# Context-pass scheduling: PE filler matmuls, earlier context key/value splits, later decay tables, reordered retention evacuations and spread token loads

A Trainium2 kernel in raw Bass, reviewed for correctness before it was run.

## The reference

~~~python
import jax, jax.numpy as jnp
from jax import lax
import numpy as np
D_MODEL = 1024
BATCH = 1
SEQ = 1024
DEPTH = 2
GRID_W = 64
CTX_LEN = 256
HEAD_DIM = 64
EPS = 1e-6
NEG_INF = -1e30
A_HEADS = 8
A_KV_HEADS = 2
A_GROUP = A_HEADS // A_KV_HEADS
A_WINDOW = 128
A_BLOCK = 128
A_WIDTH = A_HEADS * HEAD_DIM
A_KV_WIDTH = A_KV_HEADS * HEAD_DIM
ROPE_BASE = 10000.0
B_GROUPS = 4
B_WIDTH = B_GROUPS * HEAD_DIM
CONV_W = 3
R_HEADS = 4
R_WIDTH = R_HEADS * HEAD_DIM
R_CHUNK = 128
F_GROUPS = 4
F_WIDTH = F_GROUPS * HEAD_DIM
N_BRANCH = 4
IN_NAMES = ("a_q", "a_k", "a_v", "a_z", "b_u", "b_b", "b_c", "b_z", "r_q", "r_k", "r_v", "r_z", "f_u", "f_z", "merge")
IN_SIZES = (A_WIDTH, A_KV_WIDTH, A_KV_WIDTH, A_WIDTH, B_WIDTH, B_WIDTH, B_WIDTH, B_WIDTH,
            R_WIDTH, R_WIDTH, R_WIDTH, R_WIDTH, F_WIDTH, F_WIDTH, N_BRANCH * D_MODEL)
IN_WIDTH = sum(IN_SIZES)
CTX_KV_NAMES = ("a_k", "a_v", "r_k", "r_v")
kernel_name = "hybrid_gated_branch_diffusion_trunk"
def _rmsnorm(x, g):
    xf = x.astype(jnp.float32)
    y = xf * lax.rsqrt(jnp.mean(xf * xf, axis=-1, keepdims=True) + EPS)
    return (y * g.astype(jnp.float32)).astype(x.dtype)
def _head_norm(y):
    mu = jnp.mean(y, axis=-1, keepdims=True)
    var = jnp.mean(jnp.square(y - mu), axis=-1, keepdims=True)
    return (y - mu) * lax.rsqrt(var + EPS)
def _in_proj(h, w_in, names):
    offs = np.cumsum((0,) + IN_SIZES)
    sel = [i for i, nm in enumerate(IN_NAMES) if nm in names]
    if len(sel) == len(IN_NAMES):
        w = w_in
    else:
        w = jnp.concatenate([w_in[:, int(offs[i]):int(offs[i + 1])] for i in sel], axis=1)
    p = h @ w
    sizes = [IN_SIZES[i] for i in sel]
    parts = jnp.split(p, [int(s) for s in np.cumsum(sizes)[:-1]], axis=-1)
    return {IN_NAMES[i]: part for i, part in zip(sel, parts)}
def _split_heads(t, h):
    b, n, _ = t.shape
    return t.reshape(b, n, h, HEAD_DIM)
def _axial_rope(n):
    rows = n // GRID_W
    row = jnp.broadcast_to(jnp.arange(rows)[:, None], (rows, GRID_W)).reshape(-1).astype(jnp.float32)
    col = jnp.broadcast_to(jnp.arange(GRID_W)[None, :], (rows, GRID_W)).reshape(-1).astype(jnp.float32)
    half = HEAD_DIM // 2
    inv = ROPE_BASE ** (-jnp.arange(0, half, 2, dtype=jnp.float32) / half)
    ang = jnp.stack([row[:, None] * inv, col[:, None] * inv], axis=1)
    return jnp.cos(ang), jnp.sin(ang)
def _apply_rope(t, cos, sin):
    b, n, h, d = t.shape
    t = t.reshape(b, n, h, 2, 2, d // 4)
    t1, t2 = t[..., 0, :], t[..., 1, :]
    c = cos[None, :, None].astype(t.dtype)
    s = sin[None, :, None].astype(t.dtype)
    out = jnp.stack([t1 * c - t2 * s, t2 * c + t1 * s], axis=-2)
    return out.reshape(b, n, h, d)
def _window_attention(q, k, v, kc, vc, sink):
    b, s, h, d = q.shape
    nb = s // A_BLOCK
    scale = d ** -0.5
    qb = q.reshape(b, nb, A_BLOCK, A_KV_HEADS, A_GROUP, d)
    pad = ((0, 0), (A_BLOCK, A_BLOCK), (0, 0), (0, 0))
    kp = jnp.pad(k, pad).reshape(b, nb + 2, A_BLOCK, A_KV_HEADS, d)
    vp = jnp.pad(v, pad).reshape(b, nb + 2, A_BLOCK, A_KV_HEADS, d)
    kb = jnp.concatenate([kp[:, :-2], kp[:, 1:-1], kp[:, 2:]], axis=2)
    vb = jnp.concatenate([vp[:, :-2], vp[:, 1:-1], vp[:, 2:]], axis=2)
    s_loc = jnp.einsum("bnqkgd,bnjkd->bnkgqj", qb, kb).astype(jnp.float32) * scale
    blk = jnp.arange(nb)[:, None] * A_BLOCK
    qpos = blk + jnp.arange(A_BLOCK)[None, :]
    kpos = blk - A_BLOCK + jnp.arange(3 * A_BLOCK)[None, :]
    valid = ((jnp.abs(qpos[:, :, None] - kpos[:, None, :]) <= A_WINDOW)
             & (kpos[:, None, :] >= 0) & (kpos[:, None, :] < s))
    s_loc = jnp.where(valid[None, :, None, None], s_loc, NEG_INF)
    s_ctx = jnp.einsum("bnqkgd,bjkd->bnkgqj", qb, kc).astype(jnp.float32) * scale
    sink_l = jnp.broadcast_to(sink.reshape(A_KV_HEADS, A_GROUP)[:, :, None, None].astype(jnp.float32),
                              s_loc.shape[:-1] + (1,))
    p = jax.nn.softmax(jnp.concatenate([s_loc, s_ctx, sink_l], axis=-1), axis=-1)
    nloc = 3 * A_BLOCK
    nctx = kc.shape[1]
    o = (jnp.einsum("bnkgqj,bnjkd->bnqkgd", p[..., :nloc].astype(v.dtype), vb)
         + jnp.einsum("bnkgqj,bjkd->bnqkgd", p[..., nloc:nloc + nctx].astype(v.dtype), vc))
    return o.reshape(b, s, h * d)
def _context_attention(qc, kc, vc, sink):
    b, L, h, d = qc.shape
    qg = qc.reshape(b, L, A_KV_HEADS, A_GROUP, d)
    sc = jnp.einsum("bqkgd,bjkd->bkgqj", qg, kc).astype(jnp.float32) * (d ** -0.5)
    sink_l = jnp.broadcast_to(sink.reshape(A_KV_HEADS, A_GROUP)[:, :, None, None].astype(jnp.float32),
                              sc.shape[:-1] + (1,))
    p = jax.nn.softmax(jnp.concatenate([sc, sink_l], axis=-1), axis=-1)
    o = jnp.einsum("bkgqj,bjkd->bqkgd", p[..., :L].astype(vc.dtype), vc)
    return o.reshape(b, L, h * d)
def _short_conv(u, w, bias):
    up = jnp.pad(u, ((0, 0), (1, 1), (0, 0)))
    return up[:, :-2] * w[0] + up[:, 1:-1] * w[1] + up[:, 2:] * w[2] + bias
def _retention_states(k, v, lg, r0):
    b, h, n, d = k.shape
    nc = n // R_CHUNK
    idx = jnp.arange(R_CHUNK, dtype=jnp.float32)
    kc_ = k.reshape(b, h, nc, R_CHUNK, d)
    vc_ = v.reshape(b, h, nc, R_CHUNK, d)
    zeta = jnp.exp(lg[:, None] * (R_CHUNK - 1 - idx))
    incr = jnp.einsum("bhncd,bhnce->nbhde", kc_ * zeta[None, :, None, :, None], vc_)
    g_chunk = jnp.exp(lg * R_CHUNK)[None, :, None, None]
    def step(r, u):
        return g_chunk * r + u, r
    r_fin, r_prev = lax.scan(step, r0, incr)
    return r_prev, r_fin
def _retention_outputs(q, k, v, lg, r_prev):
    b, h, n, d = q.shape
    nc = n // R_CHUNK
    idx = jnp.arange(R_CHUNK, dtype=jnp.float32)
    q_ = q.reshape(b, h, nc, R_CHUNK, d)
    k_ = k.reshape(b, h, nc, R_CHUNK, d)
    v_ = v.reshape(b, h, nc, R_CHUNK, d)
    diff = idx[:, None] - idx[None, :]
    decay = jnp.where(diff >= 0, jnp.exp(lg[:, None, None] * jnp.maximum(diff, 0.0)), 0.0)
    sc = jnp.einsum("bhncd,bhnmd->bhncm", q_, k_) * decay[None, :, None]
    inner = jnp.einsum("bhncm,bhnme->bhnce", sc, v_)
    xi = jnp.exp(lg[:, None] * (idx + 1.0))
    cross = jnp.einsum("bhncd,nbhde->bhnce", q_ * xi[None, :, None, :, None], r_prev)
    return (inner + cross).reshape(b, h, n, d)
def _bidir_retention(q, k, v, qc, kc, vc, log_gamma):
    b, h, _, d = q.shape
    r0 = jnp.zeros((b, h, d, d), jnp.float32)
    y, yc = 0.0, 0.0
    for direction in range(2):
        lg = log_gamma[direction]
        fl = (lambda t: jnp.flip(t, axis=2)) if direction == 1 else (lambda t: t)
        prev_c, state_c = _retention_states(fl(kc), fl(vc), lg, r0)
        prev_x, _ = _retention_states(fl(k), fl(v), lg, state_c)
        y = y + fl(_retention_outputs(fl(q), fl(k), fl(v), lg, prev_x))
        if qc is not None:
            yc = yc + fl(_retention_outputs(fl(qc), fl(kc), fl(vc), lg, prev_c))
    y = _head_norm(y)
    yc = _head_norm(yc) if qc is not None else None
    return y, yc
def _fourier(u):
    b, n, _ = u.shape
    ug = u.reshape(b, n, F_GROUPS, HEAD_DIM).astype(jnp.float32)
    y = jnp.fft.fft2(ug, axes=(1, 3), norm="ortho").real
    return y.reshape(b, n, F_WIDTH).astype(u.dtype)
def _merge(ys, zs, merge_logits, w_os, w_out):
    b, n, _ = merge_logits.shape
    gates = jax.nn.sigmoid(merge_logits.reshape(b, n, N_BRANCH, D_MODEL))
    total = 0.0
    for i in range(N_BRANCH):
        total = total + gates[:, :, i] * ((ys[i] * jax.nn.silu(zs[i])) @ w_os[i])
    return total @ w_out
def _to_heads_first(t):
    return jnp.transpose(t, (0, 2, 1, 3)).astype(jnp.float32)
def _from_heads_first(t, dtype):
    b, h, n, d = t.shape
    return jnp.transpose(t, (0, 2, 1, 3)).reshape(b, n, h * d).astype(dtype)
def _layer(x, xc, mod_x, mod_c, cos, sin, g_pre, g_post, w_in, sink, conv_w, conv_b,
           ret_decay, w_o_attn, w_o_conv, w_o_ret, w_o_fourier, w_out, update_ctx):
    shift_x, scale_x, gate_x = jnp.split(mod_x, 3, axis=-1)
    shift_c, scale_c, gate_c = jnp.split(mod_c, 3, axis=-1)
    hx = _rmsnorm(x, g_pre) * (1.0 + scale_x) + shift_x
    hc = _rmsnorm(xc, g_pre) * (1.0 + scale_c) + shift_c
    px = _in_proj(hx, w_in, IN_NAMES)
    pc = _in_proj(hc, w_in, IN_NAMES if update_ctx else CTX_KV_NAMES)
    w_os = (w_o_attn, w_o_conv, w_o_ret, w_o_fourier)
    k_scale = HEAD_DIM ** -0.5
    q_a = _apply_rope(_split_heads(px["a_q"], A_HEADS), cos, sin)
    k_a = _apply_rope(_split_heads(px["a_k"], A_KV_HEADS), cos, sin)
    v_a = _split_heads(px["a_v"], A_KV_HEADS)
    k_ac = _split_heads(pc["a_k"], A_KV_HEADS)
    v_ac = _split_heads(pc["a_v"], A_KV_HEADS)
    y_a = _window_attention(q_a, k_a, v_a, k_ac, v_ac, sink)
    y_b = px["b_b"] * _short_conv(px["b_c"] * px["b_u"], conv_w, conv_b)
    log_gamma = jax.nn.log_sigmoid(ret_decay.astype(jnp.float32))
    q_r = _to_heads_first(_apply_rope(_split_heads(px["r_q"], R_HEADS), cos, sin))
    k_r = _to_heads_first(_apply_rope(_split_heads(px["r_k"], R_HEADS), cos, sin)) * k_scale
    v_r = _to_heads_first(_split_heads(px["r_v"], R_HEADS))
    k_rc = _to_heads_first(_split_heads(pc["r_k"], R_HEADS)) * k_scale
    v_rc = _to_heads_first(_split_heads(pc["r_v"], R_HEADS))
    q_rc = _to_heads_first(_split_heads(pc["r_q"], R_HEADS)) if update_ctx else None
    y_r, y_rc = _bidir_retention(q_r, k_r, v_r, q_rc, k_rc, v_rc, log_gamma)
    y_r = _from_heads_first(y_r, x.dtype)
    y_f = _fourier(px["f_u"])
    y = _merge((y_a, y_b, y_r, y_f), (px["a_z"], px["b_z"], px["r_z"], px["f_z"]), px["merge"], w_os, w_out)
    x_new = x + gate_x * _rmsnorm(y, g_post)
    if not update_ctx:
        return x_new, xc
    yc_a = _context_attention(_split_heads(pc["a_q"], A_HEADS), k_ac, v_ac, sink)
    yc_b = pc["b_b"] * _short_conv(pc["b_c"] * pc["b_u"], conv_w, conv_b)
    yc_r = _from_heads_first(y_rc, xc.dtype)
    yc_f = _fourier(pc["f_u"])
    yc = _merge((yc_a, yc_b, yc_r, yc_f), (pc["a_z"], pc["b_z"], pc["r_z"], pc["f_z"]), pc["merge"], w_os, w_out)
    xc_new = xc + gate_c * _rmsnorm(yc, g_post)
    return x_new, xc_new
def setup_inputs(seed: int = 0) -> dict:
    key = jax.random.key(seed)
    ks = jax.random.split(key, 18)
    f32 = jnp.float32
    def nrm(k, shape, scale):
        return jax.random.normal(k, shape, f32) * scale
    decay_base = jnp.log(2.0 ** (5.0 + jnp.arange(R_HEADS, dtype=f32)) - 1.0)
    return {
        "x": nrm(ks[0], (BATCH, SEQ, D_MODEL), 1.0),
        "c": nrm(ks[1], (BATCH, D_MODEL), 1.0),
        "ctx": nrm(ks[2], (BATCH, CTX_LEN, D_MODEL), 1.0),
        "c_ctx": nrm(ks[3], (D_MODEL,), 1.0),
        "w_ada": nrm(ks[4], (DEPTH, D_MODEL, 3 * D_MODEL), 0.5 * D_MODEL ** -0.5),
        "b_ada": nrm(ks[5], (DEPTH, 3 * D_MODEL), 0.02),
        "norm_pre": 1.0 + nrm(ks[6], (DEPTH, D_MODEL), 0.05),
        "norm_post": 1.0 + nrm(ks[7], (DEPTH, D_MODEL), 0.05),
        "w_in": nrm(ks[8], (DEPTH, D_MODEL, IN_WIDTH), D_MODEL ** -0.5),
        "attn_sink": nrm(ks[9], (DEPTH, A_HEADS), 0.5),
        "conv_w": nrm(ks[10], (DEPTH, CONV_W, B_WIDTH), CONV_W ** -0.5),
        "conv_b": nrm(ks[11], (DEPTH, B_WIDTH), 0.02),
        "ret_decay": decay_base + nrm(ks[12], (DEPTH, 2, R_HEADS), 0.1),
        "w_o_attn": nrm(ks[13], (DEPTH, A_WIDTH, D_MODEL), A_WIDTH ** -0.5),
        "w_o_conv": nrm(ks[14], (DEPTH, B_WIDTH, D_MODEL), B_WIDTH ** -0.5),
        "w_o_ret": nrm(ks[15], (DEPTH, R_WIDTH, D_MODEL), R_WIDTH ** -0.5),
        "w_o_fourier": nrm(ks[16], (DEPTH, F_WIDTH, D_MODEL), F_WIDTH ** -0.5),
        "w_out": nrm(ks[17], (DEPTH, D_MODEL, D_MODEL), D_MODEL ** -0.5),
    }
def reference(x, c, ctx, c_ctx, w_ada, b_ada, norm_pre, norm_post, w_in, attn_sink, conv_w, conv_b,
              ret_decay, w_o_attn, w_o_conv, w_o_ret, w_o_fourier, w_out):
    n = x.shape[1]
    cos, sin = _axial_rope(n)
    silu_c = jax.nn.silu(c)
    silu_cc = jax.nn.silu(c_ctx)
    xc = ctx
    for l in range(DEPTH):
        mod_x = (silu_c @ w_ada[l] + b_ada[l])[:, None, :]
        mod_c = (silu_cc @ w_ada[l] + b_ada[l])[None, None, :]
        x, xc = _layer(x, xc, mod_x, mod_c, cos, sin, norm_pre[l], norm_post[l], w_in[l], attn_sink[l],
                       conv_w[l], conv_b[l], ret_decay[l], w_o_attn[l], w_o_conv[l], w_o_ret[l],
                       w_o_fourier[l], w_out[l], l < DEPTH - 1)
    return x
_drawn_inputs = setup_inputs
def setup_inputs(seed=0):
    import zlib
    import numpy as np
    out = dict(_drawn_inputs(seed))
    spreads = {}
    factors = {'norm_post': 2.73, 'attn_sink': 8.0, 'conv_b': 8.0}
    for name, (base, spread) in spreads.items():
        noise = np.random.default_rng([zlib.crc32(name.encode()), seed]).standard_normal(out[name].shape)
        drawn = base * np.exp(spread * noise) if base else spread * noise
        out[name] = __import__('jax').numpy.asarray(drawn.astype(out[name].dtype))
    for name, factor in factors.items():
        out[name] = (out[name] * factor).astype(out[name].dtype)
    return out
~~~

## The kernel before

This version passed the check below.

Parts that the change does not touch are left out, as marked.

~~~python
from contextlib import ExitStack
import concourse.bass as bass
from concourse import mybir
import numpy as np
F32 = mybir.dt.float32
F32R = mybir.dt.float32r
BF16 = mybir.dt.bfloat16
ALU = mybir.AluOpType
ACT = mybir.ActivationFunctionType
AX = mybir.AxisListType
P = 128
D = 1024
KT = D // P
SEQ = 1024
CTX = 256
DEPTH = 2
GRID_W = 64
HD = 64
EPS = 1e-6
NEG = -1e30
HEADS = 8
RH = 4
SCALE = HD ** -0.5
UNIT = 512
RING = 4
HEAD_RING = 6
LOOK = 3
ADA_COLS = 3 * D // UNIT
STAGED = 4
LAG = 2
CTX_TURN = (4, 5, 7, 3)
SBUF_START = 16512
A_Q, A_K, A_V, A_Z, B_U, B_B, B_C, B_Z, R_Q, R_K, R_V, R_Z, F_U, F_Z, MERGE = (
    0, 4, 5, 6, 10, 12, 14, 16, 18, 20, 22, 24, 26, 28, 30)
Z_A, Z_B, Z_R, Z_F, ZT = 0, 4, 6, 8, 10
FILL = (R_Z, R_Z + 1, F_Z, F_Z + 1)
BRANCH = ((Z_A, 4), (Z_B, 2), (Z_R, 2), (Z_F, 2))
# ... lines 38 to 113 left out
def trunk(nc, a, out):
    with ExitStack() as ctx:
# ... lines 116 to 120 left out
        Z = 16384
        z_pass = {0: at("z_x", [P, 2, ZT, 512], Z), 1: at("z_c", [P, 1, ZT, 256], Z)}
        RAW = Z + 2 * ZT * 512
# ... lines 124 to 126 left out
        W = RAW + 6144
        raw_more = [at(f"w_raw_more{n}", [P, 2, 512], W + 1024 * n)[:, :, 256:512] for n in range(HEAD_RING - RING)]
        C = W + 18440
# ... lines 130 to 250 left out
        ps = ctx.enter_context(nc.psum_tensor("ps", [P, 8, 512], F32))
        x_mid = nc.dram_tensor("x_mid", (SEQ, D), F32, kind="Internal").ap()
        c_mid = nc.dram_tensor("c_mid", (CTX, D), F32, kind="Internal").ap()
        gate_rows = nc.dram_tensor("gate_rows", (DEPTH, 2, D), F32, kind="Internal").ap()
# ... lines 255 to 272 left out
        sem = {n: ctx.enter_context(nc.semaphore(n)) for n in names}
        landed = [ctx.enter_context(nc.semaphore(f"w_landed{r}")) for r in range(HEAD_RING)]
        x_in = [ctx.enter_context(nc.semaphore(f"x_in{t}")) for t in range(SEQ // P)]
        ada_in = [ctx.enter_context(nc.semaphore(f"w_ada_in{k}")) for k in range(KT)]
        ended = {who: ctx.enter_context(nc.semaphore(f"ended_{who}")) for who in ("act", "dve", "pe")}
        ada_landed = [ctx.enter_context(nc.semaphore(f"ada_landed{n}")) for n in range(STAGED)]
# ... lines 279 to 505 left out
        def _(eng):
# ... lines 507 to 535 left out
            def attention(p):
                pairs, turned_before = p.NT * 4, tally.now("over_turned")
                def widen(g):
# ... lines 539 to 541 left out
                    eng.tensor_copy(over_cols[p.s][:, g % 2, :].rearrange("p (h d) -> p h d", d=HD),
                                    soft[:, heads_of(g), 2:3].to_broadcast([P, 2, HD])).then_inc(sem["over_wide"], tally.up("over_wide"))
                def gated(group):
                    pair, qb = group // (p.NT // 2), 2 * (group % (p.NT // 2))
# ... lines 546 to 593 left out
        def _(eng):
# ... lines 595 to 598 left out
            unit = [0]
            def mm(dst, lhsT, rhs, start, stop):
                return eng.matmul(dst, lhsT, rhs, start=start, stop=stop)
            def slot():
# ... lines 603 to 605 left out
            def three(dst, a_hi, a_lo, b_hi, b_lo, start, stop):
                mm(dst, a_hi, b_hi, start, False)
                mm(dst, a_hi, b_lo, False, False)
                return mm(dst, a_lo, b_hi, False, stop)
            def add_rows(bank, first, second):
                mm(ps[0:2, bank, :], sel[:, 1:3], first, True, False)
                return mm(ps[0:2, bank, :], sel[:, 0:2], second, False, True)
            def modulation(l):
# ... lines 614 to 625 left out
                last.then_inc(sem["mod_cols"], tally.up("mod_cols"))
            def turn_tokens(p, b, k, bank):
                if k == 0:
                    eng.wait_ge(sem["normed"], tally.take("normed", p.TB))
# ... lines 630 to 638 left out
            def first_tiles(p):
# ... lines 640 to 642 left out
                for n in range(4):
# ... lines 644 to 653 left out
                    if n == 1 and p.kept:
                        eng.wait_ge(sem["raw_free"], 2 + raw_no[p.n - 1, R_V + 1] + 1)
                    for k in (2 * n, 2 * n + 1):
                        turn_tokens(p, 1, k, turn_bank(k))
# ... lines 658 to 703 left out
                            at_ = slice(p.h0 + b * p.BW, p.h0 + (b + 1) * p.BW)
                            for k in range(4):
                                kk, w = 4 * u + k, slice(k * P, (k + 1) * P)
                                last = three(ps[:, fill_bank(p, t) + b, 0:p.BW], w_hi[:, r, w], w_lo[:, r, w],
                                             hT[0][:, kk, at_], hT[1][:, kk, at_], kk == 0, kk == KT - 1)
                                if k == 3 and b == p.NB - 1:
                                    last.then_inc(sem["w_used"], tally.up("w_used"))
                                if k % 2:
                                    yield
            def fill_in(fill, parts):
                for _ in range(parts):
                    next(fill, None)
            def turn_values(p, t, before):
                eng.wait_ge(sem["proj_out"], 2 + tile_no[p.n, t] + 1)
                if before is not None:
                    eng.wait_ge(sem["raw_free"], 2 + raw_no[p.n, before] + 1)
                src = buf[raw_no[p.n, t] % 2]
                for n in range(p.NT):
                    last = eng.transpose(ps[:, 4 + n // 4, (n % 4) * P:(n % 4 + 1) * P],
                                         src[:, n * P:(n + 1) * P], ident[:, :])
                last.then_inc(sem["v_turned"], tally.up("v_turned"))
            def attention(p):
                steps = attention_steps(p)
                def window(qb):
                    if p.ctx:
                        return 0, 0
                    return max(qb - 1, 0), min(qb + 1, p.NT - 1) + 1
                def scores(n):
# ... lines 732 to 739 left out
                    if hi > lo:
                        L = (hi - lo) * P
# ... lines 742 to 750 left out
                    mm(ps[:, c + 1, 0:CTX], q, kc[:, kv, 0, :], True, False)
                    mm(ps[:, c + 1, 0:CTX], q, kc[:, kv, 1, :], False, True).then_inc(sem["score"], tally.up("score"))
                pairs, probs = len(steps) // 2, tally.now("prob")
                def turn_over(g):
# ... lines 755 to 809 left out
            def late_keys(after, p):
                eng.wait_ge(sem["raw_free"], 2 + raw_no[after.n, A_V] + 1)
                for i, n in enumerate(outside_in(p)):
                    for j in range(2):
# ... lines 814 to 851 left out
            def retention(p, fill):
# ... lines 853 to 860 left out
                        eng.wait_ge(sem["scanned"], tally.take("scanned"))
                    eng.wait_ge(sem["ret_qx"], tally.take("ret_qx"))
                    eng.wait_ge(sem["ret_y_saved"], tally.take("ret_y_saved"))
                    for h in range(RH):
                        dst = ps[:, 2 + i % 2, h * HD:(h + 1) * HD]
                        v = rv[:, n, h // 2, h % 2 * HD:h % 2 * HD + HD]
                        mm(dst, r_sc[:, i % 2, h, :], v, True, False)
                        last = mm(dst, r_qx[:, i % 2, h, :], r_prev[:, n, h, :], False, True)
                    last.then_inc(sem["ret_y"], tally.up("ret_y"))
                def turn_outputs():
                    eng.wait_ge(sem["ret_y_saved"], tally.now("ret_y_saved", 2))
                    eng.wait_ge(sem["proj_out"], 2 + tile_no[p.n, F_Z + 1] + 1)
                    for b in range(p.NB):
                        eng.wait_ge(sem["ret_norm"], tally.take("ret_norm"))
                        for j in range(2):
                            for t in range(p.TB):
                                last = eng.transpose(ps[:, 4 + 2 * j + b, t * P:(t + 1) * P],
                                                     r_y[:, b * p.TB + t, 2 * j:2 * j + 2, :], ident[:, :])
                            last.then_inc(sem["ret_yT"], tally.up("ret_yT"))
                project(p, 2, between=turn_outputs)
            def fourier(p):
                eng.wait_ge(sem["proj_out"], 2 + tile_no[p.n, F_U + 1] + 1)
                eng.wait_ge(sem["head_in"], tally.take("head_in", 16))
                if not p.ctx:
                    latent_fourier(p)
# ... lines 886 to 1030 left out
            for p in passes:
# ... lines 1032 to 1046 left out
                    project(p, 6, True)
                else:
                    pe_goes_on(eng, tally)
                    first_tiles(p)
                    project(p, 4)
                turn_values(p, A_V, None)
                if p.kept:
                    project(p, 2)
                    late_keys(p, passes[p.n - 1])
                    project(p, 2, between=lambda: late_states(passes[p.n - 1]))
                else:
                    project(p, 4)
                stage_end(eng, tally, "pe")
                attention(p)
                pe_goes_on(eng, tally)
                eng.wait_ge(sem["prob"], tally.take("prob", 2))
                project(p, 8)
                pe_goes_on(eng, tally)
                project(p, 6)
                fill = filler(p)
                fill_in(fill, 2 * p.NB)
                turn_values(p, R_V, A_V)
                fill_in(fill, 2 * p.NB)
                turn_values(p, R_V + 1, R_V)
                stage_end(eng, tally, "pe")
# ... lines 1072 to 1083 left out
        def _(eng):
# ... lines 1085 to 1096 left out
            def split_high(count):
                for _ in range(count):
# ... lines 1099 to 1104 left out
                    act(split_like(w_hi[:, r, :], u), raw_unit(u)).then_inc(sem["w_high"], tally.up("w_high"))
            def split_early(count):
                split_high(count)
                early_split[0] += count
# ... lines 1109 to 1119 left out
            def log_gamma(step):
# ... lines 1121 to 1126 left out
                else:
                    eng.wait_ge(sem["log_gamma"], tally.take("log_gamma"))
                    for d in range(2):
                        act(zeta[:, d, :], lg[:, d * RH:(d + 1) * RH], ACT.Exp, scale=small[:, 2 + d:3 + d]).then_inc(sem["act_own"], tally.up("act_own"))
                    act(gch[:, :], lgd[:, :], ACT.Exp, scale=float(P)).then_inc(sem["zeta_exp"], tally.up("zeta_exp"))
            def modulation(p):
# ... lines 1133 to 1138 left out
                for s in range(2):
                    eng.wait_ge(sem["scale_sum"], tally.take("scale_sum"))
                    act(m_part[:, s, :], ps[:, 4 + s, :]).then_inc(sem["act_own" if s == 0 else "scale_copied"],
                                                                   tally.up("act_own" if s == 0 else "scale_copied"))
                split_high(LOOK)
# ... lines 1144 to 1152 left out
            def save_gate(l):
                eng.wait_ge(sem["gate_made"], tally.take("gate_made"))
                eng.dma_start(gate_rows[l].rearrange("s (c n) -> s c n", n=256), m_gate[0:2, :, :]).then_inc(sem["gate_out"], tally.up("gate_out", 16))
            def load_tokens(p, t):
                src = ((a["ctx"][0] if p.ctx else a["x"][0]) if p.layer == 0 else (c_mid if p.ctx else x_mid))[t * P:(t + 1) * P, :]
                dst = token_tile(p, t)
                eng.dma_start(dst, src if len(dst.shape) == 2 else src.rearrange("p (a n) -> p a n", n=256)).then_inc(
                    x_in[t], tally.up(f"x_in{t}", 16))
            def tokens(p, b):
                for t in range(b * p.TB, (b + 1) * p.TB):
                    load_tokens(p, t)
# ... lines 1164 to 1171 left out
            def root(p, b):
                at_ = slice(b * p.TB, (b + 1) * p.TB)
                eng.wait_ge(sem["mean"], tally.take("mean"))
                act(n_stat[:, 2, at_], n_stat[:, 1, at_], ACT.Sqrt).then_inc(sem["root"], tally.up("root"))
            def squares(p, b):
                for t in range(b * p.TB, (b + 1) * p.TB):
                    square(p, t)
# ... lines 1179 to 1186 left out
            def evacuate(p, t, dst, func=ACT.Copy, **kw):
# ... lines 1188 to 1191 left out
                if dst is None:
                    eng.wait_ge(sem["raw_free"], tally.take("raw_free"))
                    dst = buf[raw_no[p.n, t] % 2][:, 0:p.T]
                if len(dst.shape) == 2:
# ... lines 1196 to 1199 left out
            def queries_high(p, t):
# ... lines 1201 to 1205 left out
                for hh in range(2):
                    rows = slice(hh * HD, hh * HD + HD)
                    for dst, n0, n in queries(2 * t + hh, p.T):
                        last = act(dst[rows, :], src[rows, n0:n0 + n])
                        if not (hh == 1 and n0 + n == p.T):
                            last.then_inc(sem["act_own"], tally.up("act_own"))
                last.then_inc(sem["q_high"], tally.up("q_high"))
            def values_high(p):
                eng.wait_ge(sem["v_turned"], turned_no[p.n, A_V] + 1)
                for b in range(p.NB):
                    eng.activation(vx[:, 4 * b:4 * b + 4, :, 0, :], ps[:, 4 + b, :].rearrange(
                        "p (t k d) -> p t k d", k=2, d=HD), ACT.Copy).then_inc(sem["v_high"], tally.up("v_high"))
            def tile_range(p, first, last):
                for t in range(first, last):
                    for z0, zt, count in ((A_Z, Z_A, 4), (B_Z, Z_B, 2), (R_Z, Z_R, 2), (F_Z, Z_F, 2)):
# ... lines 1221 to 1223 left out
                    else:
# ... lines 1225 to 1229 left out
                        evacuate(p, t, dst, **({"scale": SCALE} if t < A_K else {}))
            def context_high():
                eng.activation(kc[:, :, 0, :], kd_c[:, :, :], ACT.Copy).then_inc(sem["act_own"], tally.up("act_own"))
                eng.activation(vc[:, :, :, 0, :], v_c[:, :, :].rearrange("p t (k d) -> p t k d", k=2),
                               ACT.Copy).then_inc(sem["a_split_high"], tally.up("a_split_high"))
# ... lines 1235 to 1238 left out
            def attention(p):
# ... lines 1240 to 1242 left out
                def exps(n):
# ... lines 1244 to 1247 left out
                    eng.activation(prob[:, n % 4, 0:L + CTX + 1], s_view, ACT.Exp, bias=soft[:, k, 0:1], scale=1.0,
                                   accum_out=soft[:, k, 1:2]).then_inc(sem["prob"], tally.up("prob"))
                    if n + 2 < len(steps) and (n + 2) // 2 % p.NT == 0:
                        eng.wait_ge(sem["prob"], tally.now("prob"))
# ... lines 1252 to 1259 left out
                def save_over(g):
                    eng.wait_ge(sem["over_turned"], tally.take("over_turned"))
                    if g > 3:
                        eng.wait_ge(sem["weighed"], weighed + g // 2 - 1)
                    act(over[p.s][:, g % 4, :], ps[:, 6, 2 * P:3 * P]).then_inc(sem["over_saved"], tally.up("over_saved"))
                def low_half():
                    eng.wait_ge(sem["pv"], tally.take("pv"))
                    if tally.now("out_sum"):
                        eng.wait_ge(sem["out_sum"], tally.now("out_sum"))
                    tally.skip("out_sum", 1)
                    eng.activation(o_low[:, :, :].rearrange("p h n -> p (h n)"), ps[HD:P, 7, :],
                                   ACT.Copy).then_inc(sem["out_low"], tally.up("out_low"))
                if p.ctx:
                    context_high()
                sink_column(p, 1)
                pairs = len(steps) // 2
                for g in range(pairs + 3):
                    if g < pairs:
                        exps(2 * g)
                    if g > 2 and g % 2 == 0:
                        low_half()
                    if 0 < g <= pairs:
                        save(g - 1, 2)
                    if 1 < g <= pairs + 1:
                        save_over(g - 2)
                    if g < pairs:
# ... lines 1286 to 1289 left out
                tally.skip("weighed", pairs // 2)
            def decay_tables():
                eng.wait_ge(sem["ret_in"], tally.now("ret_in"))
                for h in range(RH):
                    act(xi[:, h, :], r_tab[:, 4, :], ACT.Exp, scale=lgd[:, h:h + 1]).then_inc(sem["act_own"], tally.up("act_own"))
                for h in range(RH):
                    act(r_e[:, h, 0, :], r_tab[:, 0, :], ACT.Exp, scale=lg[:, h:h + 1]).then_inc(sem["act_own"], tally.up("act_own"))
                    act(r_e[:, h, 1, :], r_tab[:, 2, :], ACT.Exp, scale=lg[:, RH + h:RH + h + 1]).then_inc(sem["ret_exp"], tally.up("ret_exp"))
            def states(p):
# ... lines 1299 to 1308 left out
            def retention(p):
                order = outside_in(p)[::-1]
                eng.dma_start(f_bd[:, :], a["dft_head"][p.s].rearrange("p c n -> p (c n)")).then_inc(sem["head_in"], tally.up("head_in", 16))
                def squares(i):
                    eng.wait_ge(sem["ret_mean"], tally.take("ret_mean"))
                    for h in range(RH):
                        if tally.now("ret_square"):
                            eng.wait_ge(sem["ret_square"], tally.now("ret_square"))
                        act(r_sq[:, :], r_y[:, order[i], h, :], ACT.Square,
                            accum_out=r_stat[:, 3, order[i] * RH + h:order[i] * RH + h + 1]).then_inc(
                                sem["ret_square"], tally.up("ret_square"))
                for i, n in enumerate(order):
                    eng.wait_ge(sem["ret_y"], tally.take("ret_y"))
                    for h in range(RH):
                        ins = act(r_y[:, n, h, :], ps[:, 2 + i % 2, h * HD:(h + 1) * HD],
                                  accum_out=r_stat[:, 0, n * RH + h:n * RH + h + 1])
                        ins.then_inc(sem["ret_y_saved"], tally.up("ret_y_saved")) if h == RH - 1 else ins.then_inc(
                            sem["act_own"], tally.up("act_own"))
                    if i == 0:
                        split_early(1)
                    if i == p.NT // 2 - p.ctx:
                        split_early(1)
                    if i > 1:
                        squares(i - 2)
                squares(p.NT - 2)
                tile_range(p, FILL[3], FILL[3] + 1)
                split_early(1)
                squares(p.NT - 1)
                eng.wait_ge(sem["ret_var"], tally.take("ret_var"))
                act(r_stat[:, 2, 0:p.NT * RH], r_stat[:, 1, 0:p.NT * RH], ACT.Sqrt).then_inc(sem["ret_root"], tally.up("ret_root"))
                tile_range(p, F_U, F_Z)
            def fourier(p):
                for n in range(p.heads):
                    eng.wait_ge(sem["four"], tally.take("four"))
                    act(f_ab[0][:, n, :, :, :].rearrange("p j c n -> p (j c n)"), ps[:, 4 + n, :]).then_inc(sem["four_hi"], tally.up("four_hi"))
                split_high(p.dft)
                tally.skip("w_used__done", p.dft)
            def gated_high(p, b):
                for tile, count in BRANCH:
                    src = z_pass[p.s][:, b, tile:tile + count, :]
# ... lines 1349 to 1361 left out
            def merge(p, b):
                tmp = tmp_blk[b]
                eng.wait_ge(sem["y_split"], tally.take("y_split__all", len(BRANCH)))
                if not p.opens:
                    eng.wait_ge(sem["gate_out"], tally.now("gate_out"))
                ada, on, latent = feeds_next(p, b), leads_on(p, b), normed_early(p, b)
                if on:
                    behind, part = passes[p.n + 1], 0
                def gate_row():
                    eng.dma_start(gp_blk[b][:, :], gate_rows[p.layer, p.s:p.s + 1, :].partition_broadcast(P)
                                  .rearrange("p a n -> p (a n)")).then_inc(sem["row_in"], tally.up("row_in", 16))
                def rows_and_tables():
                    if not ada and not p.opens:
                        gate_row()
                    if p.ctx:
                        tokens(passes[p.n + 1], 0)
                    if ada:
                        small_tables(p.layer + 1)
                        eng.dma_start(n_bias[:, :], a["b_ada_cols"][p.layer + 1]).then_inc(sem["small_in"], tally.up("small_in", 16))
                        eng.dma_start(n_post[:, :], a["norm_post_cols"][p.layer + 1]).then_inc(sem["small_in"], tally.up("small_in", 16))
                def save_parts():
                    eng.wait_ge(sem["ada_free"], tally.take("ada_free", KT))
                    eng.wait_ge(sem["ada_col"], tally.take("ada_col"))
                    for s in range(2):
                        ins = act(n_part[s][:, :, :].rearrange("p c n -> p (c n)"), ps[:, 6 + s, :])
                        ins.then_inc(sem["ada_row"], tally.up("ada_row")) if s else ins.then_inc(sem["act_own"], tally.up("act_own"))
                def body(i, first=False, parts=False, tables=False):
                    for j in range(4):
                        split_high(3 - (first and b == 0 and j == 0))
                        if first and j == (1 if p.ctx else 0):
                            rows_and_tables()
                        if first and b and j == 2:
                            send(p, b - 1)
                        eng.wait_ge(sem["w_used"], tally.take("w_used__done", 2))
                        eng.wait_ge(sem["opart_free"], tally.take("opart_free"))
                        if ada and j != 2 and not (first and j < 2):
                            eng.wait_ge(sem["gate_free"], tally.take("gate_free"))
                        act(tmp[:, j % 2, 0:p.BW], ps[:, j % 2, 0:p.BW], ACT.Sigmoid).then_inc(sem["gate"], tally.up("gate"))
                        tally.skip("w_used__done", 1)
                        if parts and j == LAG:
                            save_parts()
                        if tables and j < 3:
                            log_gamma(j)
                        if p.opens and i == 3 and j < 2:
# ... lines 1406 to 1482 left out
                def out_tiles():
                    eng.wait_ge(sem["out_mean"], tally.take("out_mean"))
                    act(stat[:, 2, 0:p.TB], stat[:, 1, 4:4 + p.TB], ACT.Sqrt).then_inc(sem["act_own"], tally.up("act_own"))
                    eng.wait_ge(sem["act_own"], tally.now("act_own"))
                    for t in range(p.TB):
                        if t + 1 < p.TB:
# ... lines 1489 to 1514 left out
                eng.wait_ge(sem["out_mean"], tally.take("out_mean"))
                act(stat[:, 2, 0:p.TB], stat[:, 1, 0:p.TB], ACT.Sqrt).then_inc(sem["out_root"], tally.up("out_root"))
            constants()
            stage_end(eng, tally, "act")
            for p in passes:
# ... lines 1520 to 1532 left out
                    modulation(p)
                norm(p)
                stage_end(eng, tally, "act")
                if not p.ctx:
                    eng.dma_start(rope_a[:, :, :], a["rope"]).then_inc(sem["rope_in"], tally.up("rope_in", 16))
                tile_range(p, A_Q, A_K)
                if not p.ctx:
                    context_high()
                tile_range(p, A_K, A_Z)
                if not p.ctx:
                    values_high(p)
                    eng.wait_ge(sem["x_out"], tally.now("x_out"))
                tile_range(p, A_Z, B_U - 1)
                eng.wait_ge(sem["proj_out"], tally.now("proj_out"))
                sink_column(p, 0)
                if p.kept:
                    states(passes[p.n - 1])
                tile_range(p, B_U - 1, B_U)
                stage_end(eng, tally, "act")
                attention(p)
                stage_end(eng, tally, "act")
                eng.dma_start(r_tab[:, :, :], a["ret"]).then_inc(sem["ret_in"], tally.up("ret_in", 16))
                tile_range(p, B_U, B_B)
                split_early(2 if p.ctx else 1)
                decay_tables()
# ... lines 1558 to 1580 left out
        def _(eng):
# ... lines 1582 to 1593 left out
            def constants():
                eng.wait_ge(sem["const_in"], tally.take("const_in", 48))
                eng.tensor_copy(ident_r[:, :], ident[:, :]).then_inc(sem["dve_own"], tally.up("dve_own"))
                for n in range(3):
                    eng.memset(sel[:, n:n + 1], float(n == 1)).then_inc(sem["dve_own"], tally.up("dve_own"))
                eng.tensor_copy(mask_r[:, :, :], m_mask[:, :, :]).then_inc(sem["dve_own"], tally.up("dve_own"))
                eng.wait_ge(sem["dve_own"], tally.now("dve_own"))
            def log_gamma(step):
# ... lines 1602 to 1711 left out
            def scaled(p, b):
                mean(p, b)
                one_over_root(p, b)
                if p.kept:
                    eng.wait_ge(sem["x_out"], 16 * (passes[0].NT + p.NT))
                for t in range(b * p.TB, (b + 1) * p.TB):
                    scale_tile(p, t)
            def shift(p, b, k, bank):
                eng.wait_ge(sem["turned"], tally.take("turned"))
                for name in ("hT_low", "hT_low_odd"):
# ... lines 1722 to 1751 left out
            def to(p, t, outs, last=True):
                src = buf[raw_no[p.n, t] % 2]
                placed(p, t)
                if not p.ctx:
                    eng.wait_ge(sem["raw_free"], tally.now("raw_free"))
                    eng.stream_shuffle(turned[:, 0:p.T], src[:, 0:p.T], [(i + 16) % 32 for i in range(32)]).then_inc(sem["dve_own"], tally.up("dve_own"))
                    eng.wait_ge(sem["dve_own"], tally.now("dve_own"))
# ... lines 1759 to 1762 left out
                for n, (dst, row, rows) in enumerate(outs):
                    x = src[row:row + rows, 0:p.T]
                    ins = eng.tensor_copy(dst, x) if p.ctx else tt(dst, x, turned[row:row + rows, 0:p.T], ALU.add)
                    ins.then_inc(sem["raw_free"], tally.up("raw_free")) if last and n == len(outs) - 1 else ins.then_inc(sem["dve_own"], tally.up("dve_own"))
            def split_queries(p, t):
                src = buf[raw_no[p.n, A_Q + t] % 2]
# ... lines 1769 to 1778 left out
            def save_values(p, t, dst):
# ... lines 1780 to 1783 left out
                eng.tensor_copy(dst[:, n0:p.NT, :], ps[:, 3 + p.NB, 0:(p.NT - n0) * P]
                                     .rearrange("p (n d) -> p n d", d=P)).then_inc(sem["raw_free"], tally.up("raw_free"))
            def halves(first, second):
                return [(place[r:r + HD], row, HD) for place, row in ((first, 0), (second, HD)) for r in (0, HD)]
# ... lines 1788 to 1813 left out
            def r_keys(p):
                for j in range(2):
                    to(p, R_K + j, [(ret_store(p)[0][:, j, 0:p.T], 0, P)])
                if p.late:
                    behind = passes[p.n + 1]
                    mean(behind, 1)
                    one_over_root(behind, 1)
                    eng.wait_ge(sem["x_out"], 16 * (passes[0].NT + behind.NT))
                for j in range(2):
                    if p.late:
# ... lines 1824 to 1827 left out
                if p.late:
                    scale_tile(behind, behind.TB + 3)
            def context_low():
                eng.wait_ge(sem["a_split_high"], tally.take("a_split_high"))
                tt(kc[:, :, 1, :], kd_c[:, :, :], kc[:, :, 0, :].bitcast(F32), ALU.subtract).then_inc(
# ... lines 1833 to 1835 left out
            def attention(p):
# ... lines 1837 to 1839 left out
                def maximum(n):
                    c = 2 * (n % 2)
                    eng.wait_ge(sem["score"], tally.take("score"))
                    view = ps[:, c:c + 2, :].rearrange("p a n -> p (a n)")[
                        :, 512 - width(steps[n][0]):513 + CTX]
                    eng.tensor_reduce(soft[:, n % 4, 0:1], view, AX.X, ALU.max, negate=True).then_inc(
                        sem["max"], tally.up("max"))
                wide, saved = tally.now("over_wide"), tally.now("over_saved")
                def one_over(g):
                    eng.wait_ge(sem["prob"], tally.take("prob", 2))
                    if g > 1:
                        eng.wait_ge(sem["over_wide"], wide + g - 1)
                    eng.reciprocal(soft[:, heads_of(g), 2:3], soft[:, heads_of(g), 1:2]).then_inc(sem["one_over"], tally.up("one_over"))
                def low(g, c):
                    blocks = chunk(p, steps[2 * g][0], c)
# ... lines 1855 to 1859 left out
                        tt(pT_lo[:, 2 * c:2 * c + blocks, heads_of(g), :], turned_chunk(c, blocks), high, ALU.subtract).then_inc(
                            sem[f"pT_low{c}"], tally.up(f"pT_low{c}"))
                def add_halves(g):
                    eng.wait_ge(sem["out_low"], tally.take("out_low"))
                    if tally.now("gated") + g > 1:
                        eng.wait_ge(sem["gated"], tally.now("gated", g - 1))
                    for half in range(2):
                        rows = slice(half * HD, half * HD + HD)
                        ins = tt(o_sum[rows, g % 2, :, :], ps[0:HD, 7, :].rearrange("p (h n) -> p h n", h=4)[:, half::2, :],
                                 o_low[:, half::2, :], ALU.add)
                        ins.then_inc(sem["out_sum"], tally.up("out_sum")) if half else ins.then_inc(
                            sem["dve_own"], tally.up("dve_own"))
                if p.ctx:
                    context_low()
                pairs, groups = len(steps) // 2, len(steps) // 4
                for g in range(pairs + 3):
                    if 1 < g <= pairs + 1:
                        low(g - 2, 2)
                    if g < pairs:
                        maximum(2 * g)
                    if 1 < g <= pairs + 1:
                        low(g - 2, 0)
                    if 0 < g <= pairs:
                        one_over(g - 1)
                    if 1 < g <= pairs + 1:
                        low(g - 2, 1)
# ... lines 1886 to 1893 left out
            def convolution(p):
                for j in range(2):
# ... lines 1896 to 1898 left out
                    eng.memset(c_cu[:, j, 2 + p.T:3 + p.T], 0.0).then_inc(sem["dve_own"], tally.up("dve_own"))
                    tt(c_cu[:, j, 2:2 + p.T], src[:, 0:p.T], c_u[:, j, 0:p.T]).then_inc(sem["raw_free"], tally.up("raw_free"))
                    eng.wait_ge(sem["raw_free"], tally.now("raw_free"))
                    eng.wait_ge(sem["dve_own"], tally.now("dve_own"))
                    y, u = c_y[:, j, 0:p.T], c_cu[:, j, :]
# ... lines 1904 to 1911 left out
                for j in range(2):
                    placed(p, B_Z + j)
                    zz = z_tile(p, Z_B + j)[:, :, 0, :]
                    tt(zz, zz, c_y[:, j, 0:p.T].rearrange("p (b n) -> p b n", b=p.NB)).then_inc(sem["dve_own"], tally.up("dve_own"))
            def decay_tables():
                eng.wait_ge(sem["ret_exp"], tally.take("ret_exp", RH))
                for d in range(2):
# ... lines 1919 to 2049 left out
            def merge(p, b):
# ... lines 2051 to 2058 left out
                def early_norm(i, j):
                    if i == 1 and j == 3:
                        mean(latent, 0)
                    if i == 2 and j == 3:
                        one_over_root(latent, 0)
                        if latent.layer:
                            eng.wait_ge(sem["x_out"], 16 * (passes[0].NT + p.TB))
                    if i == 3:
                        scale_tile(latent, j)
# ... lines 2068 to 2207 left out
            for p in passes:
                if p.late:
                    a_keys(p)
                    r_keys(p)
                    tally.skip("w_used__done", 2 * len(p.tiles))
                    continue
                if p.ctx:
                    modulation(p)
                norm(p)
                stage_end(eng, tally, "dve")
                if not p.ctx:
                    eng.wait_ge(sem["rope_in"], tally.take("rope_in", 16))
                for t in range(4):
                    split_queries(p, t)
                a_keys(p)
                if not p.ctx:
                    context_low()
                if p.kept:
                    states(passes[p.n - 1])
                    last_states(passes[p.n - 1], 0)
                stage_end(eng, tally, "dve")
                attention(p)
                stage_end(eng, tally, "dve")
                convolution(p)
                decay_tables()
                stage_end(eng, tally, "dve")
                if not p.ctx:
                    eng.wait_ge(sem["rope_in"], tally.take("rope_in", 16))
                for j in range(2):
                    to(p, R_Q + j, halves(qd[:, 2 * j, 0:p.T], qd[:, 2 * j + 1, 0:p.T]))
                r_keys(p)
                stage_end(eng, tally, "dve")
                states(p)
                retention(p)
                stage_end(eng, tally, "dve")
                fourier(p)
                tally.skip("w_used__done", units_of(p))
                stage_end(eng, tally, "dve")
                gated_low(p, 0)
                for b in range(p.NB):
                    merge(p, b)
                if p.kept:
                    stage_end(eng, tally, "dve")
INPUTS = ("x", "ctx", "w_ada", "b_ada", "norm_post", "w_in", "attn_sink", "ret_decay", "w_o_attn", "w_out")
TABLES = ("rope", "dft_x", "dft_c", "dft_head", "mask", "ident", "ret", "small")
def kernel(**inputs):
# ... lines 2254 to 2267 left out
    aps = {n[3:]: nc.dram_tensor(n, v.shape, mybir.dt.from_np(v.dtype), kind="ExternalInput").ap()
           for n, v in arrays.items()}
    out = nc.dram_tensor("out", (1, SEQ, D), F32, kind="ExternalOutput").ap()
# ... lines 2271 to 2273 left out
~~~

## The change

The change shortens the stalls of the context pass. The PE runs discarded matmuls where it would otherwise idle, so that its clock stays up. The high/low split of the context keys and values moves out of attention into the projection stage, and the decay tables move behind the retention keys on the Vector engine. The Scalar engine takes the last fill tile and a Sqrt table load before the last retention output, and the next pass's token loads are spread over several merge steps.

~~~diff
--- before.py
+++ after.py
@@ -712,8 +712,11 @@
                                     yield
             def fill_in(fill, parts):
                 for _ in range(parts):
                     next(fill, None)
+            def keep_busy(bank, count):
+                for _ in range(count):
+                    mm(ps[:, bank, 0:2 * P], ident_r[:, :], mask_r[:, :, :], True, True)
             def turn_values(p, t, before):
                 eng.wait_ge(sem["proj_out"], 2 + tile_no[p.n, t] + 1)
                 if before is not None:
                     eng.wait_ge(sem["raw_free"], 2 + raw_no[p.n, before] + 1)
@@ -869,8 +872,10 @@
                     last.then_inc(sem["ret_y"], tally.up("ret_y"))
                 def turn_outputs():
                     eng.wait_ge(sem["ret_y_saved"], tally.now("ret_y_saved", 2))
                     eng.wait_ge(sem["proj_out"], 2 + tile_no[p.n, F_Z + 1] + 1)
+                    if p.ctx:
+                        keep_busy(4, 20)
                     for b in range(p.NB):
                         eng.wait_ge(sem["ret_norm"], tally.take("ret_norm"))
                         for j in range(2):
                             for t in range(p.TB):
@@ -1055,8 +1060,10 @@
                     late_keys(p, passes[p.n - 1])
                     project(p, 2, between=lambda: late_states(passes[p.n - 1]))
                 else:
                     project(p, 4)
+                if p.ctx:
+                    keep_busy(1, 16)
                 stage_end(eng, tally, "pe")
                 attention(p)
                 pe_goes_on(eng, tally)
                 eng.wait_ge(sem["prob"], tally.take("prob", 2))
@@ -1268,10 +1275,8 @@
                         eng.wait_ge(sem["out_sum"], tally.now("out_sum"))
                     tally.skip("out_sum", 1)
                     eng.activation(o_low[:, :, :].rearrange("p h n -> p (h n)"), ps[HD:P, 7, :],
                                    ACT.Copy).then_inc(sem["out_low"], tally.up("out_low"))
-                if p.ctx:
-                    context_high()
                 sink_column(p, 1)
                 pairs = len(steps) // 2
                 for g in range(pairs + 3):
                     if g < pairs:
@@ -1317,8 +1322,13 @@
                         act(r_sq[:, :], r_y[:, order[i], h, :], ACT.Square,
                             accum_out=r_stat[:, 3, order[i] * RH + h:order[i] * RH + h + 1]).then_inc(
                                 sem["ret_square"], tally.up("ret_square"))
                 for i, n in enumerate(order):
+                    if i + 1 == p.NT:
+                        tile_range(p, FILL[3], FILL[3] + 1)
+                        split_early(1)
+                        act(soft[:, 0, 3:4], small[:, 0:1], ACT.Sqrt).then_inc(sem["act_own"], tally.up("act_own"))
+                        eng.wait_ge(sem["act_own"], tally.now("act_own"))
                     eng.wait_ge(sem["ret_y"], tally.take("ret_y"))
                     for h in range(RH):
                         ins = act(r_y[:, n, h, :], ps[:, 2 + i % 2, h * HD:(h + 1) * HD],
                                   accum_out=r_stat[:, 0, n * RH + h:n * RH + h + 1])
@@ -1329,12 +1339,10 @@
                     if i == p.NT // 2 - p.ctx:
                         split_early(1)
                     if i > 1:
                         squares(i - 2)
-                squares(p.NT - 2)
-                tile_range(p, FILL[3], FILL[3] + 1)
-                split_early(1)
-                squares(p.NT - 1)
+                for i in range(p.NT - 2, p.NT):
+                    squares(i)
                 eng.wait_ge(sem["ret_var"], tally.take("ret_var"))
                 act(r_stat[:, 2, 0:p.NT * RH], r_stat[:, 1, 0:p.NT * RH], ACT.Sqrt).then_inc(sem["ret_root"], tally.up("ret_root"))
                 tile_range(p, F_U, F_Z)
             def fourier(p):
@@ -1372,10 +1380,8 @@
                                   .rearrange("p a n -> p (a n)")).then_inc(sem["row_in"], tally.up("row_in", 16))
                 def rows_and_tables():
                     if not ada and not p.opens:
                         gate_row()
-                    if p.ctx:
-                        tokens(passes[p.n + 1], 0)
                     if ada:
                         small_tables(p.layer + 1)
                         eng.dma_start(n_bias[:, :], a["b_ada_cols"][p.layer + 1]).then_inc(sem["small_in"], tally.up("small_in", 16))
                         eng.dma_start(n_post[:, :], a["norm_post_cols"][p.layer + 1]).then_inc(sem["small_in"], tally.up("small_in", 16))
@@ -1389,8 +1395,10 @@
                     for j in range(4):
                         split_high(3 - (first and b == 0 and j == 0))
                         if first and j == (1 if p.ctx else 0):
                             rows_and_tables()
+                        if p.opens and 0 < 4 * i + j <= 4:
+                            load_tokens(latent, 4 * i + j - 1)
                         if first and b and j == 2:
                             send(p, b - 1)
                         eng.wait_ge(sem["w_used"], tally.take("w_used__done", 2))
                         eng.wait_ge(sem["opart_free"], tally.take("opart_free"))
@@ -1541,9 +1549,13 @@
                 tile_range(p, A_K, A_Z)
                 if not p.ctx:
                     values_high(p)
                     eng.wait_ge(sem["x_out"], tally.now("x_out"))
-                tile_range(p, A_Z, B_U - 1)
+                if p.ctx:
+                    tile_range(p, A_Z, A_Z + 2)
+                    eng.wait_ge(sem["raw_free"], 2 + raw_no[p.n, A_V] + 1)
+                    context_high()
+                tile_range(p, A_Z + 2 * p.ctx, B_U - 1)
                 eng.wait_ge(sem["proj_out"], tally.now("proj_out"))
                 sink_column(p, 0)
                 if p.kept:
                     states(passes[p.n - 1])
@@ -1868,10 +1880,8 @@
                         ins = tt(o_sum[rows, g % 2, :, :], ps[0:HD, 7, :].rearrange("p (h n) -> p h n", h=4)[:, half::2, :],
                                  o_low[:, half::2, :], ALU.add)
                         ins.then_inc(sem["out_sum"], tally.up("out_sum")) if half else ins.then_inc(
                             sem["dve_own"], tally.up("dve_own"))
-                if p.ctx:
-                    context_low()
                 pairs, groups = len(steps) // 2, len(steps) // 4
                 for g in range(pairs + 3):
                     if 1 < g <= pairs + 1:
                         low(g - 2, 2)
@@ -2219,24 +2229,23 @@
                     eng.wait_ge(sem["rope_in"], tally.take("rope_in", 16))
                 for t in range(4):
                     split_queries(p, t)
                 a_keys(p)
-                if not p.ctx:
-                    context_low()
+                context_low()
                 if p.kept:
                     states(passes[p.n - 1])
                     last_states(passes[p.n - 1], 0)
                 stage_end(eng, tally, "dve")
                 attention(p)
                 stage_end(eng, tally, "dve")
                 convolution(p)
-                decay_tables()
                 stage_end(eng, tally, "dve")
                 if not p.ctx:
                     eng.wait_ge(sem["rope_in"], tally.take("rope_in", 16))
                 for j in range(2):
                     to(p, R_Q + j, halves(qd[:, 2 * j, 0:p.T], qd[:, 2 * j + 1, 0:p.T]))
                 r_keys(p)
+                decay_tables()
                 stage_end(eng, tally, "dve")
                 states(p)
                 retention(p)
                 stage_end(eng, tally, "dve")
~~~

## The check

The check is the build for the chip, then a run in the instruction-level simulator with its race detector on. The run must end, and the outputs must be finite and agree with the reference within bounds. The ways it can end:

A. it passes
B. a data race: two accesses to the same memory (SBUF, PSUM or DRAM) that nothing orders, a PSUM bank conflict among them
C. a semaphore race: a wait that different increments can meet, or an increment or clear that is not ordered with a wait and can change what the wait sees
D. deadlock or hang: instructions wait on each other for ever, whether the build finds the cycle, the simulator stops, or the run times out
E. NaN or inf turns up in an output or on the way
F. wrong values: finite, but they differ from the reference by more than the check allows
G. a read of memory that was never written or still holds another tile's data, or an access out of bounds
H. the build refuses the kernel: no space, an operand or instruction that the hardware rules do not allow, or a check of the builder such as low-precision accumulation
I. the chip stops the program with an error

## The review, before the run

**PSUM bank 1, `keep_busy(1, 16)`.** This place deserves the least trust.
- The 16 matmuls write `ps[:, 1, 0:256]` after tile 9 (`B_U - 1`) and before `stage_end(eng, tally, "pe")`. They wait on nothing.
- Bank 1 looks free because the context pass has one block per tile. The projection appears to alternate between banks 0 and 2, although that code is not shown.
- The attention view `ps[:, c:c + 2, :]…[:, 512 - width : 513 + CTX]` ends at flat index 768, which is bank `c + 1`, column 256. For even steps that is bank 1, and it holds the sink logit.
- The Scalar engine runs `sink_column(p, 0)` in this same stage, after evacuating tile 8 and before tile 9. It therefore appears to write bank 1 on all partitions.
- On ordering, `2 + tile_no + 1` implies that PE tile t waits for the evacuation of tile t-2. Before tile 9 the PE knows only that tile 7 is out, while the sink write follows tile 8. The first thing joining the two engines is `stage_end`, which comes after the filler.
- The bytes are disjoint (0:256 against 256), but bank and quadrants are the same. The Trainium skill's PSUM page says different engines on one bank and quadrant collide even at disjoint columns, and that the guard must be per bank.
- In time, the sink probably lands during tile 9's matmuls, but no semaphore enforces it. The new `raw_free` wait and `context_high()` ahead of tile 8's evacuation let the Scalar engine fall further behind.
- Before the change, the PE's first bank 1 write after the sink was `scores(0)`, behind the stage barrier.

**PSUM bank 4, `keep_busy(4, 20)`.** It follows the waits for all `ret_y_saved` and for `F_Z + 1` in `proj_out`, so the fill tiles are evacuated. Vector-engine reads of bank 4 for R_V precede the `ret_qx` increments that the PE has waited for. The later transposes overwrite the bank on the same engine. Safe.

**Filler operands.** `ident_r` and `mask_r` are written in `constants()` before a stage barrier. `mask_r` as [128, 2, 128] would fill 256 columns. The mask value -1e30 is finite, and the results are never read.

**Context split.** `context_high` reads `kd_c` and `v_c`. The wait `2 + raw_no[p.n, A_V] + 1` covers `save_values`, and through in-order completion the earlier key copies. That writer needs only the PE transposes issued after tile 5, so no cycle with tiles 6 and 7 appears. `context_low` still takes one `a_split_high` per `context_high`. The latent passes already make this split in the same stage, so the buffer lifetimes look compatible.

**Decay tables.** `ret_exp` is still taken RH times, and the result is ready before the barrier ahead of `states`. Inputs `r_e` and `r_tab` must now survive the R_Q and R_K copies. The hidden memory map decides that.

**Retention order.** Before the last `ret_y`, the Scalar engine waits for fill tile `F_Z + 1`. The PE's bank rotation asks only for the save two steps earlier at the last output, and the fill must finish ahead of F_U. With NT = 2, save 0 is done before the new wait, and both early splits at i = 0 are kept. No hang found. `soft[:, 0, 3:4]` needs a fourth column and memory that is free then. `small[:, 0:1]` must be non-negative for Sqrt. Neither declaration is visible.

**Token loads.** Steps 1 to 4 load tiles 0 to 3 once each, with the same per-tile `x_in` counts. `early_norm` takes the mean at i = 1, j = 3. Squares issued during i = 1 would find their loads already queued. Issuing later cannot create a new hazard with the earlier users of the destination.

**Numerics.** No arithmetic changes, only its place in the schedule.

The remaining doubt is whether the detector judges PSUM by bank or by byte. The Vector engine records `saved = tally.now("over_saved")` although the visible consumers of `over` seem to lie elsewhere. That hints at existing per-bank ordering in shared bank 6.

Chances: A 34%, B 46%, C 2%, D 5%, E 2%, F 4%, G 3%, H 3%, I 1%.

Forecast: B.

## The result

The version failed with a data race.

~~~text
PsumBankConflict: PSUM bank conflict (core 0): PE WRITE(ps) and the earlier Activation WRITE(ps) both use PSUM bank 1, partitions 0-31, and nothing orders them: the earlier instruction is Activation instruction #67 and engine PE is only synchronized with Activation instructions through #64. Two engines may not access one 2048-byte PSUM bank within the same 32-partition quadrant at the same time, reads included and whether or not their bytes overlap (here partitions 0-127 on Activation and 0-127 on PE): the bank is one single-ported RAM per partition and the hardware does not arbitrate. On trn2 the NEFF runs to completion and NRT reports TRAINIUM_NC_ERROR_TYPE_PSUM_COLLISION (NRT_EXEC_COMPLETED_WITH_ERR, code 1004), a colliding read can return corrupted data and a colliding Activation or DVE write is mostly dropped; measured for every pairing of a PE write, an Activation read or write and a DVE read or write in one block, clean across quadrants and across banks. Order the two with a semaphore wait, or put them on different banks. (neuron-cc's scheduler fences such pairs, in a pass concourse does not run; Tile serializes the accesses to each PSUM bank.)
Prior Instruction I-14223 : ACT Activation wait:S[proj_out]>=11 out=[dt.float32@ps_set+768:[[4096, 128], [1, 1]]] in=[dt.float32@sink_69_set:[[8, 128], [1, 1]], 0, 1, 0] func=ActivationFunctionType.Copy  update:S[sink_col]++1
Current Instruction I-2999 :  PE Matmult out=[dt.float32@ps_set+512:[[4096, 128], [1, 256]]] in=[dt.float32r@mask_r_60_set:[[256, 128], [1, 256]], dt.float32r@ident_r_59_set:[[128, 128], [1, 128]]] start_tensor_calc=True stop_tensor_calc=True tile_size=(128, 128) tile_position=(0, 0) 
~~~

## The repair

A later version passed the same check. Against the failing version:

~~~diff
--- before.py
+++ after.py
@@ -1056,19 +1056,20 @@
                     project(p, 4)
                 turn_values(p, A_V, None)
                 if p.kept:
                     project(p, 2)
                     late_keys(p, passes[p.n - 1])
                     project(p, 2, between=lambda: late_states(passes[p.n - 1]))
                 else:
                     project(p, 4)
                 if p.ctx:
-                    keep_busy(1, 16)
+                    eng.wait_ge(sem["proj_out"], tally.now("proj_out", 1))
+                    keep_busy(0, 16)
                 stage_end(eng, tally, "pe")
                 attention(p)
                 pe_goes_on(eng, tally)
                 eng.wait_ge(sem["prob"], tally.take("prob", 2))
                 project(p, 8)
                 pe_goes_on(eng, tally)
                 project(p, 6)
                 fill = filler(p)
                 fill_in(fill, 2 * p.NB)
~~~

## Why

The fault is `keep_busy(1, 16)`, which the change puts between the context pass's last projection tile of the stage and `stage_end(eng, tally, "pe")`. Each call of `mm(ps[:, bank, 0:2 * P], ident_r[:, :], mask_r[:, :, :], True, True)` writes 256 columns of PSUM bank 1 on all 128 partitions. No wait stands between `project(p, 4)` and it.

In the same stage the Scalar engine runs `sink_column(p, 0)`. Its body is left out, but the message prints its output as `ps_set+768:[[4096, 128], [1, 1]]`. A bank is 512 elements, so 768 is 512 + 256: bank 1, column 256, every partition. The matmul's output starts at 512 and runs for 256 columns, so it covers bank 1, columns 0 to 255. The bytes do not overlap, but the bank and the partitions do, and the message says that is enough.

The sink write waits for `proj_out` at 11. In the context pass the Scalar engine runs `tile_range(p, A_Z + 2 * p.ctx, B_U - 1)`, which is tile 8 alone, then `eng.wait_ge(sem["proj_out"], tally.now("proj_out"))`, then `sink_column(p, 0)`. Other lines wait for `2 + tile_no[p.n, t] + 1`, and 2 + 8 + 1 = 11. This fits the first pass with tile 8 numbered 8. So the sink follows tile 8's evacuation.

On the PE side the filler follows the matmuls of tile 9 (`B_U - 1`). The message says that the PE is synchronized with Activation instructions through #64 only, and the sink is #67. The first place shown where the two engines meet after the sink is `stage_end`, behind the filler. Before the change no shown PE line wrote bank 1 between the sink and that barrier, so the sink needed no order of its own.

The repair has two lines. `keep_busy(0, 16)` removes the reported conflict, because the filler no longer touches the bank that the sink writes. The new wait, `eng.wait_ge(sem["proj_out"], tally.now("proj_out", 1))`, makes bank 0 usable. If the PE's last taken value is tile 7's (10), the wait is for 11, the evacuation of tile 8, which would be the tile that last used bank 0. The bodies of `tally` and `slot()` are left out, so this reading is an inference.

If the wait is for 11, it alone would not have cured bank 1. The sink itself waits for `proj_out` at 11 and runs after it, so a PE that has seen 11 still knows nothing of the sink. The bank move without the wait was not run.

This is a cure and not a silencing: the conflicting pair no longer shares a bank, and a real semaphore wait is added before the new bank is used.

The other parts of the change stay as they are in the version that passed: `keep_busy(4, 20)`, the earlier `context_high` and `context_low`, the later `decay_tables`, the retention reordering and the spread token loads. The reported pair involves none of them.

The evidence does not say which instruction Activation #64 is. Keeping bank 1 and making the PE wait on `sem["sink_col"]`, which the sink write increments, might also work, but was not run.

## On a chip

It could do harm on a chip: the Trainium skill's PSUM page reports that a TensorE write and a ScalarE write to one bank and quadrant at the same time raise `PSUM_COLLISION` (status 1004) and mostly drop the ScalarE write, which here is the sink logit that the softmax uses. That needs the two to overlap in time; nothing in the code forbids it, and no chip run shows whether they would.

## The review in hindsight

The review named the fault, the instruction pair and the letter. The deciding step was to flatten the attention view `512 - width(steps[n][0]):513 + CTX`, find that its last element is bank 1, column 256, and place `sink_column(p, 0)` between tiles 8 and 9 on the Scalar engine. It then asked what the PE knew at the filler and found nothing that joins the two engines before `stage_end`. The message confirms offset 768, the place after tile 8 (the sink waits for `proj_out` at 11) and the missing order.

One real flaw remains in the weighing. The review closed with "The remaining doubt is whether the detector judges PSUM by bank or by byte" and left 34% on a pass, though it had already cited the per-bank rule for disjoint columns. Its remark that the new wait and `context_high()` let the Scalar engine "fall further behind" was not needed for the forecast: the message complains of missing order, and reports the sink as the earlier instruction.

## What to carry to other kernels

Matmuls whose results are thrown away still write PSUM, so they need the same ordering as real ones. When filler work is added to a bank, list every access of the other engines to that whole bank in the same stretch, single-column writes included, and find a semaphore wait that orders each one before or after the filler. A wait on an event that comes before the other engine's write, such as the tile evacuation ahead of it, does not order that write.
